# A change to a kernel

A Trainium2 kernel in raw Bass. Each change is traced through the code before it is run; then its result is given, and at the end why.

## The inputs

From the reference program:

~~~python
D_MODEL = 1024
BATCH = 1
SEQ = 256
DEPTH = 1
N_MEM = 256
D_MIX = D_MODEL
HEAD_DIM = 64
NSA_HEADS = 8
NSA_KV_HEADS = 2
NSA_WIDTH = NSA_HEADS * HEAD_DIM
NSA_KV_WIDTH = NSA_KV_HEADS * HEAD_DIM
CONV_WIDTH = D_MIX - NSA_WIDTH
CONV_K = 3
CMP_LEN = 32
CMP_STRIDE = 16
CMP_HIDDEN = 256
SEL_LEN = 64
N_SEL = 16
WINDOW = 512
Q_BLK = 128
ROPE_THETA = 10000.0
XATTN_HEADS = 4
XATTN_HEAD_DIM = D_MODEL // XATTN_HEADS
N_EXPERTS = 32
TOP_K = 4
D_FF = D_MODEL
SWIGLU_LIMIT = 7.0
SWIGLU_ALPHA = 1.702
MOE_BLK = 128
RMS_EPS = 1e-5
NEG_INF = -1e30
FORCED = 1e30
IN_SIZES = (NSA_WIDTH, NSA_KV_WIDTH, NSA_KV_WIDTH, NSA_KV_WIDTH, NSA_KV_WIDTH, NSA_KV_WIDTH, NSA_KV_WIDTH, 3 * NSA_HEADS, CONV_WIDTH, CONV_WIDTH, CONV_WIDTH)
IN_COLS = NSA_WIDTH + 6 * NSA_KV_WIDTH + 3 * NSA_HEADS + 3 * CONV_WIDTH
kernel_name = 'hymba_nsa_shortconv_moe_block'
~~~

The reference program's inputs, by name, type and shape:

~~~text
x: float32 [1, 256, 1024]
mem: float32 [1, 256, 1024]
positions: int32 [1, 256]
g_mix_norm: float32 [1, 1024]
w_mix_in: float32 [1, 1024, 2840]
cmp_pos_k: float32 [1, 32, 64]
cmp_pos_v: float32 [1, 32, 64]
cmp_w1_k: float32 [1, 2048, 256]
cmp_b1_k: float32 [1, 256]
cmp_w2_k: float32 [1, 256, 64]
cmp_w1_v: float32 [1, 2048, 256]
cmp_b1_v: float32 [1, 256]
cmp_w2_v: float32 [1, 256, 64]
conv_w: float32 [1, 3, 512]
g_nsa_out: float32 [1, 512]
g_conv_out: float32 [1, 512]
w_mix_out: float32 [1, 1024, 1024]
g_xattn_norm: float32 [1, 1024]
g_mem_norm: float32 [1, 1024]
w_xq: float32 [1, 1024, 1024]
w_xkv: float32 [1, 1024, 2048]
w_xo: float32 [1, 1024, 1024]
g_moe_norm: float32 [1, 1024]
w_router: float32 [1, 1024, 32]
b_router: float32 [1, 32]
w_gate_up: float32 [1, 32, 1024, 2048]
b_gate_up: float32 [1, 32, 2048]
w_down: float32 [1, 32, 1024, 1024]
b_down: float32 [1, 32, 1024]
g_final: float32 [1024]
~~~

## The kernel

This version passes the check below. Parts that the changes do not touch are left out, as marked.

~~~python
import numpy as np
import concourse.bass as bass
from concourse import mybir
from contextlib import ExitStack
F32 = mybir.dt.float32
F32R = mybir.dt.float32r
BF16 = mybir.dt.bfloat16
I32 = mybir.dt.int32
ALU = mybir.AluOpType
ACT = mybir.ActivationFunctionType
AX = mybir.AxisListType.X
P = 128
BANK = 512
D = 1024
S = 256
T = S // P
KC = D // P
# ... lines 18 to 26 left out
E = 32
FF = 1024
# ... lines 29 to 39 left out
R_MIX, R_XA, R_MEM, R_MOE, R_NSA, R_CNV, R_B1, R_CW, R_POS, R_END, R_XG = 0, 8, 16, 24, 32, 36, 40, 44, 56, 88, 88
def links(eng, default):
    count = {}
    def link(ins, sem=None):
        sem = default if sem is None else sem
# ... lines 45 to 49 left out
def trunk(nc, x, mem, positions, g_mix_norm, w_mix_in, cmp_pos_k, cmp_pos_v, cmp_w1_k, cmp_b1_k,
# ... lines 51 to 54 left out
    with ctx:
        def sb(name, shape, dt=F32):
            return ctx.enter_context(nc.sbuf_tensor(name, shape, dt))
        def sem(name):
            return ctx.enter_context(nc.semaphore(name))
        with ExitStack() as early:
            def parts(name, shape):
                return early.enter_context(nc.sbuf_tensor(name, shape, F32R))
            R_p = parts("R_p", [P, 24576])
            XM_p, MK_p = parts("XM_p", [P, 4096]), parts("MK_p", [P, 2048])
            convT_p = parts("convT_p", [P, 1024])
            A_p, H_p, XMT_p = parts("A_p", [P, 8192]), parts("H_p", [P, T * D]), parts("XMT_p", [P, 4096])
            QK_p = parts("QK_p", [P, 4096])
        R = sb("R", [P, 24576])
        XM = sb("XM", [P, 4096])
        MK = sb("MK", [P, KC, S])
        convT = sb("convT", [P, CC, S])
        A = sb("A", [P, 8192])
        H = sb("H", [P, T, D])
        XMT = sb("XMT", [P, 4096])
        QK = sb("QK", [P, 4096])
        for part, whole in ((QK_p, QK), (R_p, R), (XM_p, XM), (MK_p, MK), (convT_p, convT), (A_p, A), (H_p, H), (XMT_p, XMT)):
# ... lines 77 to 81 left out
        MV = mem_raw
        xtf, mtf = XMT[:, 0:2048], XMT[:, 2048:4096]
        XT = xtf.rearrange("p (k n) -> p k n", k=KC)
        ROW_AT = [(R, R_p, kc * ROWC) for kc in range(6)] + [(R, R_p, 22528), (A, A_p, ROWB * ROWC)]
# ... lines 86 to 89 left out
        w_o2 = R[:, 16384:24576].rearrange("p (h k n) -> p h k n", h=2, k=KC)
        tail = R[:, 16384:24576]
        w_a = A[:, :].rearrange("p (k n) -> p k n", k=KC)
# ... lines 93 to 95 left out
        prm = sb("prm", [P, R_END + KC])
# ... lines 97 to 107 left out
        QA, KA = QK[:, 0:2048], QK[:, 2048:4096]
# ... lines 109 to 130 left out
        xsf = XM[:, 0:2048]
        mkf = MK[:, :, :].rearrange("p a b -> p (a b)")
        x_hi = XS_p[:, :].rearrange("p (k n) -> p k n", k=KC)
        x_lo = XMT_p[:, 0:2048].rearrange("p (k n) -> p k n", k=KC)
        m_hi = XMT_p[:, 2048:4096].rearrange("p (k n) -> p k n", k=KC)
# ... lines 136 to 141 stand in the diff
        def raw(u):
            base, at = unit_raw(u)
            return base[:, at:at + BANK]
        def low(u):
# ... lines 146 to 157 stand in the diff
        u_sb = QA[:, 1024:2048].rearrange("p (t n) -> p t n", t=T)
        b_sb = xsf[:, 0:1024].rearrange("p (t n) -> p t n", t=T)
        conv_y = convT[:]
        sq = QA[:, 0:1024].rearrange("p (t c n) -> p t c n", t=T, c=4)
        early = R[:, 10240:12288]
# ... lines 163 to 186 left out
        U_FIRST = 2
        U_AT = {0: 6, 1: 3, 2: 5, 3: 4, 4: 4, 5: 4, 6: 4}
        U_AHEAD = 5
# ... lines 190 to 199 stand in the diff
        gcl, ucl, sgm, hmf, orow = (A[:, 5632 + 512 * i:6144 + 512 * i] for i in range(5))
        hTm = hmf.rearrange("p (c n) -> p c n", c=4)
        junk = [A[:, 5632:6656], A[:, 6656:7680]]
# ... lines 203 to 238 left out
        def bank(i, n=1):
            return ps[:, i * BANK:(i + n) * BANK]
# ... lines 241 to 243 left out
        pe_unit, act_uhi, dve_ulo = sem("pe_unit"), sem("act_uhi"), sem("dve_ulo")
# ... lines 245 to 249 left out
        ld_c1, ld_out, ld_xv, ld_xk, ld_q2, ld_o2 = (sem("ld_c1"), sem("ld_out"), sem("ld_xv"),
                                                            sem("ld_xk"), sem("ld_q2"), sem("ld_o2"))
        ld_bias, ld_end, ld_gain = sem("ld_bias"), sem("ld_end"), sem("ld_gain")
# ... lines 253 to 255 left out
        act_part, pool_res = sem("act_part"), sem("pool_res")
# ... lines 257 to 261 left out
        act_rows = sem("act_rows")
        dve_rem, act_trig = sem("dve_rem"), sem("act_trig")
# ... lines 264 to 272 stand in the diff
                                                         sem("dve_cp"), sem("pe_cpt"))
# ... lines 274 to 276 left out
        dve_sm = sem("dve_sm")
# ... lines 278 to 283 stand in the diff
        pe_lg, dve_ng, act_gx, dve_g, pe_cnt, dve_flg = (sem("pe_lg"), sem("dve_ng"), sem("act_gx"), sem("dve_g"),
# ... lines 285 to 304 left out
        CNV_GROUP = [(0, 2), (0, 2), (1, 3), (1, 3), (1, 3), (2, 3), (2, 3), (2, 3)]
# ... lines 306 to 311 stand in the diff
            return (FILLS * k + j) % RING
# ... lines 313 to 316 left out
        with nc.Block() as block:
            @block.sync
            def _(sp):
                sp.dma_start(gm_rows[:], g_mix_norm[0].rearrange("(k n) -> k n", n=P)).then_inc(ld_gain, 16)
                for t in range(T):
                    sp.dma_start(H[:, t, :], x_v[:, t, :]).then_inc(ld_x[t], 16)
                for kc in range(KC):
                    base, _, at = ROW_AT[kc]
                    sp.dma_start(base[:, at:at + ROWC], w_mix_in[0, kc * P:(kc + 1) * P, 0:ROWC]).then_inc(ld_row[ROW_GROUP[kc][0]], 16)
# ... lines 326 to 342 left out
                for kc in range(KC):
                    sp.dma_start(w_cnv[:, kc, :], w_mix_in[0, kc * P:(kc + 1) * P, ROWC:ROWC + 3 * CONVW]
                                 ).then_inc(ld_cnv[CNV_GROUP[kc][0]], 16)
                sp.wait_ge(pe_rk, KC)
                sp.dma_start(w_xv, chunked(w_xkv[0, :, D:2 * D])).then_inc(ld_xv, 16)
                for v, w in enumerate((cmp_w1_k, cmp_w1_v)):
                    sp.dma_start(w_c1[:, v, :, :], w[0].rearrange("(m p) n -> p m n", p=P)).then_inc(ld_c1, 16)
                sp.wait_ge(pe_hid, 1)
                sp.dma_start(w_a, chunked(w_xkv[0, :, 0:D])).then_inc(ld_xk, 16)
                sp.wait_ge(pe_unit, UNITS_V)
# ... lines 353 to 356 left out
                sp.dma_start(w_out[:, J:J + CC, :], chunked(w_mix_out[0, NSA:D, :])).then_inc(ld_out, 16)
                sp.wait_ge(pe_kT, 4)
                sp.dma_start(w_a, chunked(w_xq[0])).then_inc(ld_q2, 16)
                sp.wait_ge(pe_ss, 2)
# ... lines 361 to 370 stand in the diff
                    else:
                        f = (j - GU_FILLS) * 4 * P
                        src = w_down[0, e, f:f + 4 * P, :].rearrange("o (p c) n -> p (o c n)", c=4)
                    return sp.dma_start(ring[slot], src)
# ... lines 375 to 386 stand in the diff
                            sp.wait_ge(freed, n - RING + 1)
                        fill(slice(k, k + 1), j, ring_slot(k, j)).then_inc(arrived[ring_slot(k, j)], 16)
                sp.wait_ge(freed, FILLS * (E - 1))
                sp.dma_start(gfin, g_final.rearrange("(a n) -> a n", a=1).to_broadcast([P, D])).then_inc(ld_end, 16)
# ... lines 391 to 400 left out
                for t in range(T):
                    sp.wait_ge(f_out, t + 1)
                    sp.dma_start(out_v[:, t, :], H[:, t, :]).then_inc(st_out, 16)
                sp.wait_ge(st_out, 16 * T)
            @block.gpsimd
            def _(pool):
# ... lines 407 to 421 left out
                def weight_low(i):
                    c = MIX_ORDER[i]
                    pool.wait_ge(act_whi, i + 1)
                    nc.gpsimd.tensor_tensor(wo_lo[:, c, :], w_out[:, c, :], wo_hi[:, c, :], ALU.subtract).then_inc(pool_wlo, 1)
# ... lines 426 to 447 left out
                for n in (2, 1):
                    pool.wait_ge(act_part, 3 - n)
                    link(nc.gpsimd.tensor_tensor(b_raw[0:n * E], b_raw[0:n * E], b_prt[0:n * E], ALU.subtract), pool_res)
            @block.scalar
            def _(act):
                link = links(act, act_seq)
                def root(t, src, junk):
                    link(nc.scalar.activation(junk, src, ACT.Square, accum_out=ss[:, t:t + 1]))
                    return nc.scalar.activation(rst[:, t:t + 1], ss[:, t:t + 1], ACT.Sqrt, bias=eps[:], scale=1.0 / D)
# ... lines 457 to 460 left out
                def x_high(b):
# ... lines 462 to 464 left out
                    for a in range(2):
                        c = 2 * b + a
                        nc.scalar.activation(x_hi[:, c, :], bank(3 + 4 * (b % 2))[:, a * S:(a + 1) * S], ACT.Copy,
                                             scale=gmx[:, c:c + 1]).then_inc(act_xhi, 1)
                def row_high(kc):
                    act.wait_ge(ld_row[ROW_GROUP[kc][0]], 16 * ROW_GROUP[kc][1])
                    if kc >= ROWB:
                        act.wait_ge(pe_rk, kc - ROWB + 1)
                    base, _, at = ROW_AT[kc]
                    for n, w in ((0, BANK), (1, BANK), (2, ROWC - 2 * BANK)):
                        nc.scalar.copy(row_hi[kc % ROWB][:, n * BANK:n * BANK + w], base[:, at + n * BANK:at + n * BANK + w]
                                       ).then_inc(act_rhi, 1)
                def unit_high(u):
                    q, kc = u // KC, u % KC
                    if q < 3:
# ... lines 480 to 490 stand in the diff
                row_high(1)
# ... lines 492 to 495 left out
                for t in range(T):
                    act.wait_ge(ld_x[t], 16)
                    root(t, H[:, t, :], early_junk).then_inc(act_sqrt, 1)
                    row_high(4 + t)
                act.wait_ge(ld_mem, 32)
                for t in range(T):
                    root(2 + t, mem_raw[:, t, :], early_junk).then_inc(act_sqrt, 1)
# ... lines 503 to 512 left out
                def rows_out(t):
                    pr = bank(4 * t, 3)
                    nc.scalar.copy(kraw[:, t], pr[:, NSA:NSA + 768].rearrange("p (k n) -> p k n", k=3)[:, :, 0:P]).then_inc(act_rows, 1)
                    nc.scalar.activation(vrow[:, t, :, :], pr[:, 640:1408].rearrange("p (k n) -> p k n", k=3)[:, :, 0:P],
                                         ACT.Copy, scale=rst[:, t:t + 1]).then_inc(act_rows, 1)
# ... lines 518 to 530 left out
                act.wait_ge(pe_unit, 2 * KC)
                for t in range(T):
                    nc.scalar.activation(u_sb[:, t, :], bank(UNIT_BANKS[1][t]), ACT.Copy, scale=rst[:, t:t + 1]).then_inc(act_cb, 1)
                    unit_high(19 + t)
                def mem_high(b):
                    act.wait_ge(pe_xmT, 4 + b + 1)
                    for a in range(2):
                        c = 2 * b + a
                        nc.scalar.activation(m_hi[:, c, :], bank((0, 4, 2, 6)[b])[:, a * S:(a + 1) * S], ACT.Copy,
                                             scale=prm[:, R_MEM + c:R_MEM + c + 1]).then_inc(act_xhi, 1)
                def taps_first(i):
# ... lines 542 to 545 left out
                    nc.scalar.activation(conv_y[:, i, :], uT, ACT.Copy, scale=prm[:, R_CW + 8 + i:R_CW + 8 + i + 1]).then_inc(act_cy, 1)
# ... lines 547 to 553 left out
                unit_high(23)
# ... lines 555 to 557 left out
                for u in range(24, 28):
                    unit_high(u)
# ... lines 560 to 566 stand in the diff
                for u in range(28, UNITS_X + U_FIRST + U_AHEAD):
                    unit_high(u)
# ... lines 569 to 571 left out
                for c in range(CC):
                    nc.scalar.activation(mix_hi[1][:, c, :], conv_y[:, c, :], ACT.Copy,
                                         scale=prm[:, R_CNV + c:R_CNV + c + 1]).then_inc(act_thi, 1)
                def kv_out(i):
                    q, t = i // T, i % T
                    act.wait_ge(pe_unit, (q + 4) * KC)
                    dst = MV if q < 2 else k_rows
                    nc.scalar.activation(dst[:, t, (q % 2) * BANK:(q % 2 + 1) * BANK], bank(UNIT_BANKS[3 + q][t]), ACT.Copy,
                                         scale=rst[:, 2 + t:3 + t]).then_inc(act_kv, 1)
# ... lines 581 to 598 left out
                def hidden_out():
                    act.wait_ge(pe_hid, 1)
                    nc.scalar.copy(hid, bank(3)[:, 0:CHID]).then_inc(act_hid, 1)
                def hidden_exp():
                    act.wait_ge(dve_hx, 1)
                    nc.scalar.activation(hy, hy, ACT.Exp, scale=-2.0 * 0.7978845608028654).then_inc(act_hs, 1)
# ... lines 605 to 618 left out
                def o_high(t):
                    act.wait_ge(pe_pv, t + 1)
                    o = bank(7 if t == 0 else 3).rearrange("p (j n) -> p j n", j=J)
                    for j in range(J):
                        nc.scalar.activation(mix_hi[0][:, j, t * P:(t + 1) * P], o[:, j, :], ACT.Copy,
                                             scale=prm[:, R_NSA + j:R_NSA + j + 1]).then_inc(act_thi, 1)
# ... lines 625 to 654 left out
                        weight_high(i)
                        i += 1
# ... lines 657 to 669 stand in the diff
                        ins = nc.scalar.activation(XT[:, c, t * P:(t + 1) * P], bank(4 * t + 1)[:, (c - 4) * P:(c - 3) * P],
                                                   ACT.Copy, scale=prm[:, row + c:row + c + 1])
# ... lines 672 to 684 stand in the diff
                    act.wait_ge(dve_m2, t + 1)
                    act.wait_ge(pe_two, TWO["qT", t])
                    for h in range(XH):
                        nc.scalar.activation(P2[:, t, h, :], bank(4 * t + 2, 2)[:, h * S:(h + 1) * S], ACT.Exp,
                                             bias=cnm[:, XH * t + h:XH * t + h + 1], scale=XD ** -0.5,
                                             accum_out=csm[:, XH * t + h:XH * t + h + 1]).then_inc(act_e2, 1)
                second("qT", 1, 5, qo_second(1))
                def pv_second(t):
                    act.wait_ge(pe_two, TWO["pv", t])
                    act.wait_ge(dve_sum2, t + 1)
                    for h in (2, 3):
# ... lines 696 to 711 stand in the diff
                for t in range(T):
                    act.wait_ge(dve_h2, 2 * t + 2)
                    act.wait_ge(pe_two, TWO["oT", t])
                    root(t, H[:, t, :], early_junk).then_inc(act_rt, 1)
                    second_gain("h2T", t, R_MOE)
# ... lines 717 to 720 left out
                nc.scalar.copy(hmf, bank(X_BANK)).then_inc(m_xr, 1)
                def expert(k):
                    act.wait_ge(m_gcl, k + 1)
                    nc.scalar.activation(sgm, gcl, ACT.Sigmoid, scale=ALPHA).then_inc(m_sg, 1)
                    if k + 1 < E:
                        act.wait_ge(m_gath, k + 2)
                        nc.scalar.copy(hmf, bank(X_BANK)).then_inc(m_xr, 1)
                    act.wait_ge(m_tr, k + 1)
                    nc.scalar.copy(hmf, bank(O_BANK)).then_inc(m_hT, 1)
                    act.wait_ge(freed, FILLS * (k + 1))
                    nc.scalar.copy(orow, bank(O_BANK)).then_inc(m_o, 1)
# ... lines 732 to 735 left out
                with act.If(more > 0):
                    with act.Fori(0, ROUNDS - 1) as r:
                        on = act.value_load(flg[0:1, bass.ds(r + 1, 1)], min_val=0, max_val=1)
                        with act.If(on > 0):
                            with act.Fori(0, E) as e:
                                act.wait_ge(g_gath, r * (2 * E) + e * 2 + 1)
                                nc.scalar.copy(hmf, bank(X_BANK)).then_inc(g_sg, 1)
                                act.wait_ge(g_gcl, r * E + e + 1)
                                nc.scalar.activation(sgm, gcl, ACT.Sigmoid, scale=ALPHA).then_inc(g_sg, 1)
                                act.wait_ge(g_tr, r * E + e + 1)
                                nc.scalar.copy(hmf, bank(O_BANK)).then_inc(g_hT, 1)
                                act.wait_ge(g_freed, r * (E * FILLS) + e * FILLS + FILLS + SPARE)
                                nc.scalar.copy(orow, bank(O_BANK)).then_inc(g_o, 1)
# ... lines 749 to 756 left out
            def _(dve):
# ... lines 758 to 762 left out
                def x_low(b):
                    for a in range(2):
                        c = 2 * b + a
                        dve.wait_ge(act_xhi, 2 * b + 2)
                        V.scalar_tensor_tensor(x_lo[:, c, :], bank(3 + 4 * (b % 2))[:, a * S:(a + 1) * S], gmx[:, c:c + 1],
                                               x_hi[:, c, :], ALU.mult, ALU.subtract).then_inc(dve_xlo, 1)
                def row_low(kc):
                    base, part, at = ROW_AT[kc]
                    for n, w in ((0, BANK), (1, BANK), (2, ROWC - 2 * BANK)):
                        dve.wait_ge(act_rhi, 3 * kc + n + 1)
                        V.tensor_tensor(part[:, at + n * BANK:at + n * BANK + w], base[:, at + n * BANK:at + n * BANK + w],
# ... lines 774 to 780 stand in the diff
                row_low(1)
# ... lines 782 to 886 left out
                def conv_low():
                    dve.wait_ge(act_cy, CC + 1)
                    for c in range(CC):
                        dve.wait_ge(act_thi, c + 1)
                        V.scalar_tensor_tensor(mix_lo[1][:, c, :], conv_y[:, c, :], prm[:, R_CNV + c:R_CNV + c + 1],
# ... lines 892 to 898 stand in the diff
                            for g in range(G):
                                V.tensor_tensor(
                                    blk[i * HD:(i + 1) * HD, v, 8 * mh:8 * mh + 8, g * NCMP:(g + 1) * NCMP].rearrange("p m c -> p c m"),
                                    rows[:, g, mh:mh + NCMP, :, i],
# ... lines 903 to 909 stand in the diff
                                             [P, 2, 2, 2 * NCMP]), ALU.add))
# ... lines 911 to 913 left out
                    link(V.tensor_scalar(hy, hy, -50.0, None, ALU.max), dve_hx)
                def hidden_gelu():
                    dve.wait_ge(act_hs, 1)
# ... lines 917 to 1022 left out
                dve.wait_ge(act_sst, 1)
# ... lines 1024 to 1030 stand in the diff
                    dve.wait_ge(pe_two, TWO[what, t])
                    V.tensor_tensor(XT[:, 0:4, t * P:(t + 1) * P], bank(4 * t).rearrange("p (c n) -> p c n", c=4),
                                    prm[:, row:row + 4].unsqueeze(2).to_broadcast([P, 4, P]), ALU.mult).then_inc(dve_two, 1)
                def first(what, t, b, dst):
                    dve.wait_ge(pe_two, TWO[what, t])
                    V.tensor_copy(dst, bank(b)).then_inc(dve_two, 1)
                def reciprocal_root(t, i):
                    dve.wait_ge(act_rt, T * i + t + 1)
# ... lines 1039 to 1044 stand in the diff
                def max2(t):
                    dve.wait_ge(pe_s2, t + 1)
                    c = slice(XH * t, XH * (t + 1))
                    link(V.tensor_reduce(cnm[:, c], bank(4 * t + 2, 2).rearrange("p (h n) -> p h n", h=XH), AX, ALU.max,
                                         negate=True))
                    link(V.tensor_scalar(cnm[:, c], cnm[:, c], XD ** -0.5, None, ALU.mult), dve_m2)
# ... lines 1051 to 1060 stand in the diff
                max2(1)
                def pv_first(t):
# ... lines 1063 to 1065 left out
                    dve.wait_ge(pe_two, TWO["pv", t])
                    V.tensor_tensor(XS[:, t, 0:BANK].rearrange("p (h n) -> p h n", h=2),
# ... lines 1068 to 1079 stand in the diff
                        hn = H[:, t, n * BANK:(n + 1) * BANK]
                        link(V.tensor_tensor(hn, hn, bank(4 * t + 2 + n), ALU.add), dve_h2)
                    first_gain("h2T", t, R_MOE)
# ... lines 1083 to 1203 left out
            def _(pe):
                mm = nc.tensor.matmul
# ... lines 1206 to 1220 left out
                def split_mm(o, hi, lo, whi, wlo, kc):
                    mm(o, hi, whi, start=(kc == 0), stop=False)
                    mm(o, lo, whi, start=False, stop=False)
                    return mm(o, hi, wlo, start=False, stop=(kc == KC - 1))
                def rows(kc):
                    pe.wait_ge(dve_xlo, kc + 1)
                    _, part, at = ROW_AT[kc]
# ... lines 1228 to 1254 left out
                def unit(u):
                    q, kc = u // KC, u % KC
                    hi, lo = (x_hi, x_lo) if q < 3 else (m_hi, m_lo)
# ... lines 1258 to 1261 left out
                    last.then_inc(pe_unit, 1)
# ... lines 1263 to 1297 left out
                        tr(bank(4 * (j // 2))[:, (j % 2) * S + t * P:(j % 2) * S + (t + 1) * P], qrot[:, t, j * P:(j + 1) * P])
# ... lines 1299 to 1305 stand in the diff
                            for i in range(2):
                                last = mm(bank(b)[i * HD:(i + 1) * HD, g * S + t * P:g * S + (t + 1) * P],
                                          src[:, t, 0, g * HD:(g + 1) * HD], ident[:], start=True, stop=True)
                    last.then_inc(pe_cT, 1)
# ... lines 1310 to 1317 left out
                pe.wait_ge(act_qkT, 3)
# ... lines 1319 to 1360 left out
                def hidden():
# ... lines 1362 to 1364 left out
                    for m in range(8):
                        for h in range(2):
                            for v in range(2):
                                q = 64 * h + 32 * v
                                last = mm(bank(3)[q:q + 32, 0:CHID], blk[:, v, 8 * h + m], w_c1[:, v, 8 * h + m, :],
                                          start=(m == 0), stop=(m == 7), skip_group_check=True)
                    last.then_inc(pe_hid, 1)
                def hidden_transposes():
                    pe.wait_ge(act_hid, 1)
                    pe.wait_ge(dve_blk, 19)
# ... lines 1375 to 1381 stand in the diff
                    for g in range(G):
                        for c in range(2):
                            mm(bank(7)[g * HD:(g + 1) * HD, 128:128 + NCMP], w_c2[:, 0, c, :], hT[:, 0, c, g * NCMP:(g + 1) * NCMP],
# ... lines 1385 to 1392 left out
                def cmp_scores():
                    pe.wait_ge(dve_ckv, 2)
                    for t in range(T):
                        for j in range(J):
                            for g in range(G):
                                gp = slice(g * HD, (g + 1) * HD)
                                at = 384 + t * 60 + j * 15
# ... lines 1400 to 1426 left out
                def mix_out(t, part):
                    high, low = mix_hi[part], mix_lo[part]
# ... lines 1429 to 1454 left out
                at = [0, U_FIRST]
# ... lines 1456 to 1459 left out
                for n in range(T * J):
                    lo, hi = at[n + 1], at[n + 2]
# ... lines 1462 to 1484 left out
                    if n == 7:
# ... lines 1486 to 1490 left out
                        mix_out(0, 1).then_inc(pe_mo, 1)
# ... lines 1492 to 1495 left out
                mix_out(1, 1).then_inc(pe_mo, 1)
# ... lines 1497 to 1501 left out
                mix_out(0, 0).then_inc(pe_mo, 1)
                o_sums()
                pe.wait_ge(dve_tlo, CC + 2 * J)
                mix_out(1, 0).then_inc(pe_mo, 1)
                def halves(t):
                    return bank(4 * t), bank(4 * t + 1)
                def eight_transposes(what, t, src):
                    for c in range(KC):
# ... lines 1510 to 1542 stand in the diff
                        for c in range(2):
                            last = mm(bank(4 * t + 2, 2)[:, h * S:(h + 1) * S], qo2[:, t, 2 * h + c, :], KT[:, 2 * h + c, :],
# ... lines 1545 to 1547 left out
                ready("q", 1)
                eight_transposes("qT", 1, XS[:, 1, :])
                scores2(1)
                def p2_transposes(t):
# ... lines 1552 to 1556 left out
                    last.then_inc(pe_two, 1)
                def pv2(t):
                    ready("pT", t)
                    for h in range(XH):
                        for m in range(2):
                            last = mm(bank(4 * t + 2, 2)[:, h * XD:(h + 1) * XD], P2T[:, t, h, m, :],
                                      MV[:, m, h * XD:(h + 1) * XD], start=(m == 0), stop=(m == 1))
                    last.then_inc(pe_two, 1)
                p2_transposes(0)
                pv2(0)
                p2_transposes(1)
# ... lines 1568 to 1584 stand in the diff
                        last = mm(bank(4 * t + 2)[:, 0:E], XT[:, kc, t * P:(t + 1) * P], w_rt[:, kc, :],
                                  start=(kc == 0), stop=(kc == KC - 1))
# ... lines 1587 to 1599 left out
                mm(bank(3)[:, 0:E], tri, gt[:, 0, :], start=True, stop=True).then_inc(pe_cnt, 1)
                mm(bank(7)[:, 0:E], ones[:, 0:1].to_broadcast([P, P]), gt[:, 0, :], start=True, stop=False)
                pe.wait_ge(dve_g, 2)
                mm(bank(7)[:, 0:E], tri, gt[:, 1, :], start=False, stop=True).then_inc(pe_cnt, 1)
# ... lines 1604 to 1754 left out
~~~

## The check

Each version is built for the chip and then run in the instruction-level simulator with its race detector on. The run must end, and the outputs must be finite and agree with the reference within bounds. A version can fail by a data race, a semaphore race, a deadlock, NaN or inf, wrong values, a read of memory that it has not written, or a refusal by the build. The simulator fills memory that was never written with NaN and refuses most reads of bytes that still belong to an earlier tile.

## Change 1, to the kernel above

~~~diff
--- before.py
+++ after.py
@@ -136,6 +136,10 @@
         m_lo = MV_p.rearrange("p (k n) -> p k n", k=KC)
         def unit_raw(u):
             q, kc = u // KC, u % KC
+            if u >= UNITS_O:
+                return R, 16384 + (q - 9) * 4096 + kc * BANK
+            if u >= UNITS:
+                return A, kc * D + (q - 7) * BANK
             if q < 3:
                 return R, 10240 + kc * 3 * CONVW + (0, 2, 1)[q] * CONVW
             return (R if q < 5 else A), kc * D + ((q - 3) % 2) * BANK
@@ -146,12 +150,15 @@
             base, at = unit_raw(u)
             return (R_p if base is R else A_p)[:, at:at + BANK]
         def high(u):
+            if u >= UNITS:
+                at = (12288, 4096)[(u // KC + 1) % 2] + u % KC * BANK
+                return R_p[:, at:at + BANK]
             i = u % 4 if u < UNITS_X else u % HIB
             return (R_p[:, 8192 + i * BANK:8192 + (i + 1) * BANK] if i < 4
                     else XMT_p[:, (i - 4) * BANK:(i - 3) * BANK])
         def slot_free(u):
             return u - 3 if u < UNITS_X + 4 else max(u - HIB + 1, UNITS_X)
-        UNITS_X, UNITS_V, UNITS = 3 * KC, 5 * KC, 7 * KC
+        UNITS_X, UNITS_V, UNITS, UNITS_O = 3 * KC, 5 * KC, 7 * KC, 9 * KC
         UNIT_BANKS = [(3, 7), (2, 6), (1, 5), (3, 7), (2, 6), (2, 6), (2, 6)]
         cvw = convT[:].rearrange("p c n -> p (c n)")
         kraw = cvw[:, 0:768].rearrange("p (t k n) -> p t k n", t=T, k=3)
@@ -190,10 +197,15 @@
         KV_AFTER = {0: 0, 2: 2, 4: 4, 6: 6}
         assert U_FIRST + sum(U_AT.values()) == 4 * KC
         P2 = xsf.rearrange("p (t h n) -> p t h n", t=T, h=XH)
-        qo2 = mtf.rearrange("p (t c n) -> p t c n", t=T, c=KC)
+        qo2 = QA[:, :].rearrange("p (t c n) -> p t c n", t=T, c=KC)
+        h_hi = XMT_p[:, 0:2048].rearrange("p (k n) -> p k n", k=KC)
+        h_lo = XMT_p[:, 2048:4096].rearrange("p (k n) -> p k n", k=KC)
+        o_hi = XMT_p[:, 2048:4096].rearrange("p (t c n) -> p t c n", t=T, c=KC)
+        o_lo = QK_p[:, 2048:4096].rearrange("p (t c n) -> p t c n", t=T, c=KC)
+        sq_junk = [QK[:, 2048 + t * D:2048 + (t + 1) * D] for t in range(T)]
         P2T = xtf.rearrange("p (t h m n) -> p t h m n", t=T, h=XH, m=2)
-        ring = ([QK[:, :]] + [R[:, f * 4096:(f + 1) * 4096] for f in range(4)] + [XM[:, :]]
-                + [R[:, f * 4096:(f + 1) * 4096] for f in (4, 5)] + [A[:, 0:4096], XMT[:, :]])
+        R_slot = [R[:, f * 4096:(f + 1) * 4096] for f in range(6)]
+        ring = [R_slot[0], R_slot[2], A[:, 0:4096], XM[:, :], R_slot[3], R_slot[4], R_slot[1], R_slot[5], QK[:, :], XMT[:, :]]
         BW = 2 * FF + D
         b_raw = A[0:96, 0:BW]
         b_prt = A[0:96, 4096:4096 + BW // 2].bitcast(BF16)
@@ -264,9 +276,9 @@
         dve_cnv, dve_kT = sem("dve_cnv"), sem("dve_kT")
         act_cy = sem("act_cy")
         act_whi, pool_wlo, act_thi, dve_tlo = sem("act_whi"), sem("pool_wlo"), sem("act_thi"), sem("dve_tlo")
-        pe_qkT, act_qkT = sem("pe_qkT"), sem("act_qkT")
+        act_qkT = sem("act_qkT")
         pe_cT, dve_blk = sem("pe_cT"), sem("dve_blk")
-        pe_hid, act_hid, pe_hidT, dve_hx, act_hs, dve_hT = (sem("pe_hid"), sem("act_hid"), sem("pe_hidT"),
+        pe_hid, act_hid, dve_hx, act_hs, dve_hT = (sem("pe_hid"), sem("act_hid"),
                                                            sem("dve_hx"), sem("act_hs"), sem("dve_hT"))
         pe_ckv, dve_ckv = sem("pe_ckv"), sem("dve_ckv")
         pe_cs, dve_cx, act_ce, dve_cp, pe_cpt = (sem("pe_cs"), sem("dve_cx"), sem("act_ce"),
@@ -278,6 +290,7 @@
         pe_pv, act_osq = sem("pe_pv"), sem("act_osq")
         pe_ss, act_sst, pe_mo, dve_h1 = sem("pe_ss"), sem("act_sst"), sem("pe_mo"), sem("dve_h1")
         pe_two, dve_two, act_two = sem("pe_two"), sem("dve_two"), sem("act_two")
+        act_sp, dve_sp = sem("act_sp"), sem("dve_sp")
         act_rt, dve_rt = sem("act_rt"), sem("dve_rt")
         pe_s2, dve_m2, act_e2, dve_sum2 = sem("pe_s2"), sem("dve_m2"), sem("act_e2"), sem("dve_sum2")
         pe_xo, dve_h2 = sem("pe_xo"), sem("dve_h2")
@@ -306,6 +319,8 @@
         TWO = {x: n + 1 for n, x in enumerate([
             ("h1T", 0), ("h1T", 1), ("q", 0), ("qT", 0), ("q", 1), ("qT", 1), ("pT", 0), ("pv", 0),
             ("pT", 1), ("oT", 0), ("pv", 1), ("oT", 1), ("h2T", 0), ("h2T", 1)])}
+        EVICT = {x: n + 1 for n, x in enumerate(x for x in TWO if x[0] not in ("h1T", "oT"))}
+        SPLIT = {("h1T", 0): 0, ("h1T", 1): 2, ("oT", 0): 4, ("oT", 1): 6}
         def chunked(w):
             return w.rearrange("(k p) n -> p k n", p=P)
         def ring_slot(k, j):
@@ -361,10 +376,6 @@
                 sp.wait_ge(pe_mo, 2 * T)
                 for n in range(2):
                     sp.dma_start(w_o2[:, n], chunked(w_xo[0, :, n * BANK:(n + 1) * BANK])).then_inc(ld_o2, 16)
-                sp.wait_ge(pe_two, TWO["q", 1])
-                for part in range(3):
-                    sp.dma_start(b_raw[part * E:(part + 1) * E, 0:2 * FF], b_gate_up[0]).then_inc(ld_bias, 16)
-                    sp.dma_start(b_raw[part * E:(part + 1) * E, 2 * FF:BW], b_down[0]).then_inc(ld_bias, 16)
                 def fill(e, j, slot):
                     if j < GU_FILLS:
                         src = w_gate_up[0, e, j * 2 * P:(j + 1) * 2 * P, :].rearrange("o (p c) n -> p (o c n)", c=2)
@@ -375,12 +386,16 @@
                 for k in range(E):
                     for j in range(FILLS):
                         n = FILLS * k + j
-                        if n == 5:
+                        if n == 2:
+                            sp.wait_ge(pe_two, TWO["q", 1])
+                            for part in range(3):
+                                sp.dma_start(b_raw[part * E:(part + 1) * E, 0:2 * FF], b_gate_up[0]).then_inc(ld_bias, 16)
+                                sp.dma_start(b_raw[part * E:(part + 1) * E, 2 * FF:BW], b_down[0]).then_inc(ld_bias, 16)
+                            sp.wait_ge(act_part, 3)
+                        if n == 3:
                             sp.wait_ge(pe_two, TWO["oT", 1])
-                        if n in (6, 7):
-                            sp.wait_ge(pe_xo, n - 3)
-                        if n == 8:
-                            sp.wait_ge(act_part, 3)
+                        if n in (4, 6):
+                            sp.wait_ge(pe_xo, n // 2 + 1)
                         if n == 9:
                             sp.wait_ge(pe_lg, T)
                         if n >= RING:
@@ -480,11 +495,20 @@
                         act.wait_ge(ld_cnv[CNV_GROUP[kc][0]], 16 * CNV_GROUP[kc][1])
                     elif q < 5:
                         act.wait_ge(ld_xv, 16)
+                    elif q < 7:
+                        act.wait_ge(ld_xk, 16)
+                    elif q < 9:
+                        act.wait_ge(ld_q2, 16)
+                        act.wait_ge(pe_mo, T)
                     else:
-                        act.wait_ge(ld_xk, 16)
-                    if u >= 4:
+                        act.wait_ge(ld_o2, 32)
+                        act.wait_ge(pe_unit, UNITS + q - 8)
+                    if 4 <= u < UNITS:
                         act.wait_ge(pe_unit, slot_free(u))
-                    nc.scalar.copy(high(u), raw(u)).then_inc(act_uhi, 1)
+                    if q in (7, 8):
+                        nc.scalar.activation(high(u), raw(u), ACT.Copy, scale=prm[:, R_XA + kc:R_XA + kc + 1]).then_inc(act_uhi, 1)
+                    else:
+                        nc.scalar.copy(high(u), raw(u)).then_inc(act_uhi, 1)
                 x_high(0)
                 row_high(0)
                 x_high(1)
@@ -560,7 +584,7 @@
                 act.wait_ge(pe_unit, UNITS_X)
                 for t in range(T):
                     nc.scalar.activation(b_sb[:, t, :], bank(UNIT_BANKS[2][t]), ACT.Copy, scale=rst[:, t:t + 1]).then_inc(act_cb, 1)
-                act.wait_ge(pe_qkT, 1)
+                act.wait_ge(pe_cT, 1)
                 nc.scalar.copy(qT[:, 0:2, :].rearrange("p a n -> p (a n)"), bank(0)).then_inc(act_qkT, 1)
                 nc.scalar.copy(qT[:, 2:4, :].rearrange("p a n -> p (a n)"), bank(4)).then_inc(act_qkT, 1)
                 nc.scalar.copy(kT.rearrange("p a n -> p (a n)"), bank(2)).then_inc(act_qkT, 1)
@@ -657,13 +681,21 @@
                 act.wait_ge(pe_ss, 1)
                 nc.scalar.activation(gsr[:, 0:2], bank(3)[:, 0:2], ACT.Sqrt, bias=eps[:], scale=1.0 / CONVW).then_inc(act_sst, 1)
                 pt_out(T * J - 1)
+                for u in range(UNITS, UNITS + 2):
+                    unit_high(u)
                 o_high(1)
                 o_square(1)
+                for u in range(UNITS + 2, UNITS + 4):
+                    unit_high(u)
                 act.wait_ge(pe_ss, 2)
                 nc.scalar.activation(gsr[:, 2:4], bank(2)[:, 0:2], ACT.Sqrt, bias=eps[:], scale=1.0 / NSA).then_inc(act_sst, 1)
                 def second(what, t, b, dst, scale=None):
                     act.wait_ge(pe_two, TWO[what, t])
                     nc.scalar.activation(dst, bank(b), ACT.Copy, scale=1.0 if scale is None else scale).then_inc(act_two, 1)
+                def split_high(what, t, dst):
+                    act.wait_ge(pe_two, TWO[what, t])
+                    for h in range(2):
+                        nc.scalar.copy(dst[:, 4 * h:4 * h + 4, :], bank(4 * t + h).rearrange("p (c n) -> p c n", c=4)).then_inc(act_sp, 1)
                 def second_gain(what, t, row):
                     act.wait_ge(pe_two, TWO[what, t])
                     for c in range(4, KC):
@@ -672,13 +704,19 @@
                     ins.then_inc(act_two, 1)
                 def qo_second(t):
                     return qo2[:, t, 4:8, :].rearrange("p c n -> p (c n)")
+                for u in range(UNITS + 4, UNITS + 8):
+                    unit_high(u)
                 for t in range(T):
                     act.wait_ge(dve_h1, T + t + 1)
-                    root(t, H[:, t, :], mtf[:, t * D:(t + 1) * D]).then_inc(act_rt, 1)
-                    second_gain("h1T", t, R_XA)
+                    root(t, H[:, t, :], sq_junk[t]).then_inc(act_rt, 1)
+                    split_high("h1T", t, h_hi[:, :, t * P:(t + 1) * P])
+                    for u in range(UNITS + 8 + 4 * t, UNITS + 12 + 4 * t):
+                        unit_high(u)
                 act.wait_ge(dve_rt, 1)
                 second("q", 0, 3, XS[:, 0, BANK:D], rst[:, 0:1])
                 second("qT", 0, 1, qo_second(0))
+                for u in range(UNITS_O, UNITS_O + 4):
+                    unit_high(u)
                 act.wait_ge(dve_rt, 2)
                 second("q", 1, 7, XS[:, 1, BANK:D], rst[:, 1:2])
                 def exps2(t):
@@ -696,16 +734,26 @@
                         ins = nc.scalar.activation(XS[:, t, h * XD:(h + 1) * XD], bank(4 * t + 3)[:, (h - 2) * XD:(h - 1) * XD],
                                                    ACT.Copy, scale=csm[:, XH * t + h:XH * t + h + 1])
                     ins.then_inc(act_two, 1)
+                for u in range(UNITS_O + 4, UNITS_O + 8):
+                    unit_high(u)
                 exps2(0)
+                for u in range(UNITS_O + 8, UNITS_O + 10):
+                    unit_high(u)
                 second("pT", 0, 1, P2T[:, 0, 2:4].rearrange("p h m n -> p (h m n)"))
                 exps2(1)
+                for u in range(UNITS_O + 10, UNITS_O + 12):
+                    unit_high(u)
+                pv_second(0)
+                second("pT", 1, 5, P2T[:, 1, 2:4].rearrange("p h m n -> p (h m n)"))
+                for u in range(UNITS_O + 12, UNITS_O + 14):
+                    unit_high(u)
+                split_high("oT", 0, o_hi[:, 0])
+                pv_second(1)
+                for u in range(UNITS_O + 14, UNITS_O + 16):
+                    unit_high(u)
+                split_high("oT", 1, o_hi[:, 1])
                 act.wait_ge(ld_bias, 16 * 6)
                 nc.scalar.copy(b_prt, b_raw).then_inc(act_part, 1)
-                pv_second(0)
-                second("pT", 1, 5, P2T[:, 1, 2:4].rearrange("p h m n -> p (h m n)"))
-                second("oT", 0, 1, qo_second(0))
-                pv_second(1)
-                second("oT", 1, 5, qo_second(1))
                 for n in (2, 1):
                     act.wait_ge(pool_res, 3 - n)
                     nc.scalar.copy(b_prt[0:n * E], b_raw[0:n * E]).then_inc(act_part, 1)
@@ -774,7 +822,11 @@
                                         row_hi[kc % ROWB][:, n * BANK:n * BANK + w], ALU.subtract).then_inc(dve_rlo, 1)
                 def unit_low(u):
                     dve.wait_ge(act_uhi, u + 1)
-                    V.tensor_tensor(low(u), raw(u), high(u), ALU.subtract).then_inc(dve_ulo, 1)
+                    if UNITS <= u < UNITS_O:
+                        V.scalar_tensor_tensor(low(u), raw(u), prm[:, R_XA + u % KC:R_XA + u % KC + 1], high(u),
+                                               ALU.mult, ALU.subtract).then_inc(dve_ulo, 1)
+                    else:
+                        V.tensor_tensor(low(u), raw(u), high(u), ALU.subtract).then_inc(dve_ulo, 1)
                 x_low(0)
                 row_low(0)
                 x_low(1)
@@ -892,7 +944,7 @@
                                                mix_hi[1][:, c, :], ALU.mult, ALU.subtract).then_inc(dve_tlo, 1)
                 def blocks(v):
                     dve.wait_ge(pool_cst, 6)
-                    dve.wait_ge(pe_cT, v + 1)
+                    dve.wait_ge(pe_cT, v + 2)
                     for i in range(2):
                         rows = bank(6 - 2 * v)[i * HD:(i + 1) * HD, :].rearrange("p (g c m i) -> p g c m i", g=G, m=8, i=2)
                         for mh in range(2):
@@ -903,7 +955,7 @@
                                     prm[i * HD:(i + 1) * HD, R_POS + 16 * v + 8 * mh:R_POS + 16 * v + 8 * mh + 8
                                         ].unsqueeze(1).to_broadcast([HD, NCMP, 8]), ALU.add).then_inc(dve_blk, 1)
                 def hidden():
-                    dve.wait_ge(pe_hidT, 1)
+                    dve.wait_ge(pe_hid, 2)
                     link(V.tensor_tensor(hx.rearrange("p (c v n) -> p v c n", v=2, c=2),
                                          bank(7)[:, 0:128].rearrange("p (c v n) -> p v c n", v=2, c=2)[:, :, :, 0:2 * NCMP],
                                          prm[:, R_B1:R_B1 + 4].rearrange("p (v c) -> p v c", v=2).unsqueeze(3).to_broadcast(
@@ -1024,7 +1076,11 @@
                 link(V.reciprocal(gsr[:, 0:2], gsr[:, 0:2]))
                 conv_rows(0)
                 conv_rows(1)
+                for u in range(UNITS, UNITS + 2):
+                    unit_low(u)
                 o_low(1)
+                for u in range(UNITS + 2, UNITS + 4):
+                    unit_low(u)
                 dve.wait_ge(act_sst, 2)
                 link(V.reciprocal(gsr[:, 2:4], gsr[:, 2:4]))
                 def first_gain(what, t, row):
@@ -1039,6 +1095,11 @@
                     link(V.reciprocal(rst[:, t:t + 1], rst[:, t:t + 1]), dve_rt)
                 def qo_first(t):
                     return qo2[:, t, 0:4, :].rearrange("p c n -> p (c n)")
+                def split_low(what, t, high, low):
+                    for h in range(2):
+                        dve.wait_ge(act_sp, SPLIT[what, t] + h + 1)
+                        V.tensor_tensor(low[:, 4 * h:4 * h + 4, :], bank(4 * t + h).rearrange("p (c n) -> p c n", c=4),
+                                        high[:, 4 * h:4 * h + 4, :], ALU.subtract).then_inc(dve_sp, 1)
                 def q_rows(t):
                     dve.wait_ge(pe_two, TWO["q", t])
                     V.tensor_scalar(XS[:, t, 0:BANK], bank(4 * t + 2), rst[:, t:t + 1], None, ALU.mult).then_inc(dve_two, 1)
@@ -1051,10 +1112,17 @@
                 for t in range(T):
                     dve.wait_ge(pe_mo, T + t + 1)
                     add_rows(t, MIX_BANKS[0][t], gsr[:, 2 + t:3 + t], dve_h1)
-                    first_gain("h1T", t, R_XA)
+                    if t == 0:
+                        for u in range(UNITS + 4, UNITS + 8):
+                            unit_low(u)
+                    split_low("h1T", t, h_hi[:, :, t * P:(t + 1) * P], h_lo[:, :, t * P:(t + 1) * P])
                     reciprocal_root(t, 0)
+                    for u in range(UNITS + 8 + 4 * t, UNITS + 12 + 4 * t):
+                        unit_low(u)
                 q_rows(0)
                 first("qT", 0, 0, qo_first(0))
+                for u in range(UNITS_O, UNITS_O + 4):
+                    unit_low(u)
                 q_rows(1)
                 first("qT", 1, 4, qo_first(1))
                 max2(0)
@@ -1068,12 +1136,20 @@
                                     bank(4 * t + 2).rearrange("p (h n) -> p h n", h=2),
                                     csm[:, XH * t:XH * t + 2].unsqueeze(2).to_broadcast([P, 2, XD]), ALU.mult
                                     ).then_inc(dve_two, 1)
+                for u in range(UNITS_O + 4, UNITS_O + 10):
+                    unit_low(u)
                 first("pT", 0, 0, P2T[:, 0, 0:2].rearrange("p h m n -> p (h m n)"))
+                for u in range(UNITS_O + 10, UNITS_O + 12):
+                    unit_low(u)
                 pv_first(0)
                 first("pT", 1, 4, P2T[:, 1, 0:2].rearrange("p h m n -> p (h m n)"))
-                first("oT", 0, 0, qo_first(0))
+                for u in range(UNITS_O + 12, UNITS_O + 14):
+                    unit_low(u)
+                split_low("oT", 0, o_hi[:, 0], o_lo[:, 0])
                 pv_first(1)
-                first("oT", 1, 4, qo_first(1))
+                for u in range(UNITS_O + 14, UNITS_O + 16):
+                    unit_low(u)
+                split_low("oT", 1, o_hi[:, 1], o_lo[:, 1])
                 for t in range(T):
                     for n in range(2):
                         dve.wait_ge(pe_xo, 2 * t + n + 1)
@@ -1299,7 +1375,7 @@
                 for kd in range(2):
                     for t in range(T):
                         last = tr(bank(2)[:, kd * S + t * P:kd * S + (t + 1) * P], krot[:, t, 1 + kd, :])
-                last.then_inc(pe_qkT, 1)
+                last.then_inc(pe_cT, 1)
                 def cmp_transposes(b, src):
                     for g in range(G):
                         for t in range(T):
@@ -1375,7 +1451,7 @@
                     for c in range(2):
                         last = mm(bank(7)[:, c * 64:(c + 1) * 64], hid[:, c * P:(c + 1) * P], fold.rearrange("p v n -> p (v n)"),
                                   start=True, stop=True)
-                    last.then_inc(pe_hidT, 1)
+                    last.then_inc(pe_hid, 1)
                 def cmp_kv():
                     pe.wait_ge(dve_hT, 1)
                     pe.wait_ge(ld_misc, 64)
@@ -1510,33 +1586,31 @@
                         last = tr(bank(4 * t + c // 4)[:, (c % 4) * P:(c % 4 + 1) * P], src[:, c * P:(c + 1) * P])
                     last.then_inc(pe_two, 1)
                 def ready(what, t):
-                    pe.wait_ge(dve_two, TWO[what, t])
-                    pe.wait_ge(act_two, TWO[what, t])
-                def half_rows(t, n, lhs, w):
+                    pe.wait_ge(dve_two, EVICT[what, t])
+                    pe.wait_ge(act_two, EVICT[what, t])
+                def half_rows(what, t, n):
                     for c in range(KC):
-                        last = mm(bank(4 * t + 2 + n), lhs(c), w(c, n), start=(c == 0), stop=(c == KC - 1))
+                        u = (UNITS if what == "h1T" else UNITS_O) + n * KC + c
+                        if c % 4 == 0:
+                            pe.wait_ge(dve_sp, SPLIT[what, t] + c // 4 + 1)
+                        if t == 0:
+                            pe.wait_ge(dve_ulo, u + 1)
+                        if what == "h1T":
+                            hi, lo = h_hi[:, c, t * P:(t + 1) * P], h_lo[:, c, t * P:(t + 1) * P]
+                        else:
+                            hi, lo = o_hi[:, t, c, :], o_lo[:, t, c, :]
+                        last = split_mm(bank(4 * t + 2 + n), hi, lo, high(u), low(u), c)
                     return last
-                def wq(c, n):
-                    return w_a[:, c, n * BANK:(n + 1) * BANK]
-                def wo(c, n):
-                    return w_o2[:, n, c, :]
-                def ht(t):
-                    return lambda c: XT[:, c, t * P:(t + 1) * P]
-                def ot(t):
-                    return lambda c: qo2[:, t, c, :]
                 pe.wait_ge(dve_h1, T + 1)
                 eight_transposes("h1T", 0, H[:, 0, :])
-                ready("h1T", 0)
-                pe.wait_ge(ld_q2, 16)
-                half_rows(0, 0, ht(0), wq)
+                half_rows("h1T", 0, 0)
                 pe.wait_ge(dve_h1, T + 2)
                 eight_transposes("h1T", 1, H[:, 1, :])
-                half_rows(0, 1, ht(0), wq).then_inc(pe_two, 1)
-                ready("h1T", 1)
-                half_rows(1, 0, ht(1), wq)
+                half_rows("h1T", 0, 1).then_inc(pe_two, 1)
+                half_rows("h1T", 1, 0).then_inc(pe_unit, 1)
                 ready("q", 0)
                 eight_transposes("qT", 0, XS[:, 0, :])
-                half_rows(1, 1, ht(1), wq).then_inc(pe_two, 1)
+                half_rows("h1T", 1, 1).then_inc(pe_two, 1)
                 def scores2(t):
                     ready("qT", t)
                     for h in range(XH):
@@ -1568,17 +1642,14 @@
                 ready("pv", 0)
                 eight_transposes("oT", 0, XS[:, 0, :])
                 pv2(1)
-                pe.wait_ge(ld_o2, 32)
-                ready("oT", 0)
-                half_rows(0, 0, ot(0), wo).then_inc(pe_xo, 1)
+                half_rows("oT", 0, 0).then_inc(pe_xo, 1)
                 ready("pv", 1)
                 eight_transposes("oT", 1, XS[:, 1, :])
-                half_rows(0, 1, ot(0), wo).then_inc(pe_xo, 1)
-                ready("oT", 1)
-                half_rows(1, 0, ot(1), wo).then_inc(pe_xo, 1)
+                half_rows("oT", 0, 1).then_inc(pe_xo, 1)
+                half_rows("oT", 1, 0).then_inc(pe_xo, 1)
                 pe.wait_ge(dve_h2, 2)
                 eight_transposes("h2T", 0, H[:, 0, :])
-                half_rows(1, 1, ot(1), wo).then_inc(pe_xo, 1)
+                half_rows("oT", 1, 1).then_inc(pe_xo, 1)
                 def router(t):
                     ready("h2T", t)
                     for kc in range(KC):
~~~

### Trace

1. The diff in order.
- `unit_raw`, `high`, `UNITS_O`: new units 56..71 (raw A) and 72..87 (raw R 16384..24575), highs at R 12288 or R 4096.
- Views: `qo2` to QA; `h_hi`/`h_lo` in XMT; `o_hi` in XMT 2048+, `o_lo` in QK 2048+; `sq_junk` in QK 2048+; `ring` reordered.
- Semaphores: `pe_qkT` into `pe_cT`, `pe_hidT` into `pe_hid`; new `act_sp`, `dve_sp`; tables `EVICT`, `SPLIT`.
- SP: bias loads move to n == 2; gates at n = 2, 3, 4, 6, 9.
- ACT and DVE: `unit_high`/`unit_low` for 56..87, `split_high`/`split_low`, bias part later.
- PE: `half_rows` becomes a split product with new waits; one new increment of `pe_unit`.

2. Unit geometry. KC = 8, UNITS = 56, UNITS_O = 72. Unit 56: q = 7, raw A 0..511, high R 12288. Unit 64: q = 8, raw A 512..1023, high R 4096. Unit 72: q = 9, raw R 16384, high `(12288, 4096)[10 % 2]` = 12288. Unit 80: q = 10, raw R 20480, high R 4096. Unit 87 ends at R 24575, high ending at 8191. The raws agree with `w_a` ("p (k n)", D per chunk) and `w_o2` (h, k, n). No index leaves its tensor.

3. Merged semaphores. Does one wait accept the wrong increment? `pe_cT` goes 1 (q/k transposes), then 2 and 3 (cmp transposes); ACT waits 1 and `blocks(v)` waits `v + 2`. `pe_hid` goes 1 (`hidden`), then 2 (`hidden_transposes`), and DVE `hidden` waits 2. All increments sit on matmuls; the Trainium skill states that matmuls start and complete in program order. Closed.

4. `EVICT` drops h1T and oT: q0 = 1, qT0 = 2, q1 = 3, qT1 = 4, pT0 = 5, pv0 = 6, pT1 = 7, pv1 = 8, h2T = 9, 10. DVE increments in that order, since `split_low` uses `dve_sp`. ACT does the same: q0, qT0, q1, qT1, pT0, pv0, pT1, pv1, h2T. `SPLIT` is 0, 2, 4, 6 and each split adds two. The counts agree.

5. Split hand-over. `split_high` reads bank 4t+h and increments `act_sp`; `split_low` waits `SPLIT + h + 1`, so DVE enters bank 4t+h only after ACT left it. PE waits `SPLIT + c // 4 + 1` on `dve_sp`; `c` 0..3 reads columns 0..3 of the first half. Bank 0 is rewritten by qT 0 only after `ready("q", 0)`, and `q_rows(0)` follows both h1T `split_low` calls on DVE. Closed.

6. First product. PE runs transposes h1T 0 (`pe_two` 1), then `half_rows("h1T", 0, 0)` waiting `dve_ulo` 57..64. ACT makes highs 56, 57, then 58, 59, then 60..63; DVE makes the lows in the same order. `half_rows("h1T", 0, 1)` needs `dve_ulo` up to 72. Units 64..67 follow the t = 0 split and 68..71 the t = 1 split, which needs `pe_two` 2 from transposes issued earlier. PE's `dve_h1` T + 2 comes from `add_rows(1)`, behind lows 64..67 only. No cycle.

7. Early waits on ACT. Unit 56 waits `ld_q2` and `pe_mo` 2. SP issues that load after `pe_kT` 4. `mix_out(1, 1)` is printed after the head loop and before the two NSA-part products, so waiting on it ahead of `o_high(1)` closes no cycle visible here. Its own waits are partly left out.

8. `sq_junk[0]` is written after `dve_h1` 3, which follows `pe_mo` 3, while `mix_out(1, 0)` may still run. Does that product read QK 2048..4095? The placement of `mix_hi[0]` and `mix_lo[0]` is left out, so this stays undecided.

9. Ring. n = 0, 1 fill R 0 and R 8192 after `pe_mo` 4. n = 2 fills A 0..4095 after `pe_two` 5 (last read of the q weights) and `act_part` 3. n = 3 fills XM after oT 1. n = 4 waits `pe_xo` 3, the last n = 0 half, which covers R 12288 and, at n = 5, R 16384. n = 6 waits `pe_xo` 4, covering R 4096, R 20480 and `o_lo` in QK at n = 8. n = 9 waits `pe_lg` 2 for XMT. Ten slots, as before. The chain to `act_part` 3 needs `ld_o2`, issued earlier, and no later fill. Closed.

10. Reuse of the high buffers. Units 72..87 overwrite the highs of 56..71 under `act.wait_ge(pe_unit, UNITS + q - 8)`. For q = 9 that is 56 + 1 = 57; for q = 10 it is 56 + 2 = 58. Which increments bring `pe_unit` there? `unit(u)` ends with `last.then_inc(pe_unit, 1)`, one per unit, 56 in total; `kv_out` confirms this scale with `(q + 4) * KC`, up to 56.

11. The diff adds only `half_rows("h1T", 1, 0).then_inc(pe_unit, 1)`, giving 57. That meets q = 9: R 12288 has then been read for both t. The other half is `half_rows("h1T", 1, 1).then_inc(pe_two, 1)`, with no `pe_unit`. Could another line supply the 58th? New PE calls are all in the diff: `half_rows("h1T", 0, 1)` increments `pe_two` and the oT halves increment `pe_xo`. Unchanged omitted lines belong to a program whose largest printed `pe_unit` target is 56, and one of them incrementing it further has no printed sign.

12. Following the stop. ACT does 72..79 (q = 9), then `exps2(0)`, then `unit_high(80)`. 80 // 8 = 10, so it waits for 58 while the count stays at 57. ACT never reaches `second("pT", 0, ...)`. DVE passes lows 76..79, then `unit_low(80)` waits `act_uhi` 81 and stops. PE may finish the P2 transposes for t = 0, but `pv2(0)` starts with `ready("pT", 0)`, needing `dve_two` and `act_two` 5, so PE stops too. SP waits at n = 2 for `act_part` 3, which ACT would supply later. Every engine the experts need is stuck.

13. Is the wait perhaps skipped? `q < 9` is false for q = 10 and the `else` branch is unconditional. The `4 <= u < UNITS` test guards only the old slot wait. Nothing skips it.

14. Weighing. The missing 58th increment holds on every schedule, by the printed counts. The `sq_junk` placement is met earlier but is only possible, on unseen layout. Splits, evictions, ring gates and merged semaphores closed. The forecast is a hang at ACT's `unit_high(80)`.

Verdict before the run: it deadlocks (chance of passing: 5 in 100).

### Result

The version deadlocked.

~~~text
DeadlockException: Deadlock detected!
simulate(): machine quiescent with 20 timeline(s) still parked — deadlock:
  core 0 I-118: parked on SemWait { wait: SyncWait { sync_type: semaphore, id: 139, ant_name: Some("act_part"), wait_mode: sem_ge_imm, wait_value: Some(3), wait_reg: None }, receive_overhead_ns: 0 }
  core 0 I-1190: parked on SemWait { wait: SyncWait { sync_type: semaphore, id: 106, ant_name: Some("pe_unit"), wait_mode: sem_ge_imm, wait_value: Some(58), wait_reg: None }, receive_overhead_ns: 8 }
  core 0 I-2259: parked on SemWait { wait: SyncWait { sync_type: semaphore, id: 107, ant_name: Some("act_uhi"), wait_mode: sem_ge_imm, wait_value: Some(81), wait_reg: None }, receive_overhead_ns: 7 }
  core 0 I-4344: parked on SemWait { wait: SyncWait { sync_type: semaphore, id: 189, ant_name: Some("dve_two"), wait_mode: sem_ge_imm, wait_value: Some(5), wait_reg: None }, receive_overhead_ns: 12 }
  core 0 I-643: parked on SemWait { wait: SyncWait { sync_type: semaphore, id: 188, ant_name: Some("pe_two"), wait_mode: sem_ge_imm, wait_value: Some(11), wait_reg: None }, receive_overhead_ns: 35 }
[cut]
~~~

## Trying a fix

Steps 10 to 12 found this fault. ACT, in `unit_high(80)`, is parked on `pe_unit` 58; only 57 increments come. DVE's `act_uhi` 81 and PE's `dve_two` 5 follow. The repair must wait for `half_rows("h1T", 1, 1)`, which already signals `pe_two` 5, `TWO["q", 1]`. The message is cut.

~~~diff
--- before.py
+++ after.py
@@ -503,5 +503,8 @@
                     else:
                         act.wait_ge(ld_o2, 32)
-                        act.wait_ge(pe_unit, UNITS + q - 8)
+                        if q == 9:
+                            act.wait_ge(pe_unit, UNITS + 1)
+                        else:
+                            act.wait_ge(pe_two, TWO["q", 1])
                     if 4 <= u < UNITS:
                         act.wait_ge(pe_unit, slot_free(u))
~~~

The `pe_two` increment for `("q", 1)` sits on the last matmul of `half_rows("h1T", 1, 1)`, the last product that reads the highs in R 4096 to 8191, so units 80 to 87 overwrite them safely. PE reaches it without any of those units, and the later ACT, DVE and PE orders show no cycle. The remaining risk is a race: `sq_junk` or the new highs may overlap operands of `mix_out(1, 0)`, whose placement is left out. A pass is likelier than not. Chance of passing: 82 in 100.

The patched version passed the check.

The run confirms that the wait for q = 10 can be met and that the check finds no race in the version; the patched version was not run on a chip. The patch cures the fault: the wait still follows the last read of R 4096 to 8191. It gives up no overlap, because `second("q", 1, 7, ...)` already made ACT wait for `TWO["q", 1]`. The forecast's worry about `sq_junk` and the new highs did not come true.

## Why change 1 failed

A wait for at least a count can end only if the increments that can reach it sum to at least that count. This follows from the code, so a chip would hang too; the Trainium skill's page on debugging hangs lists unsatisfiable semaphore waits as a cause. Before the change, `half_rows` read `w_a` and `w_o2` directly, so no high buffer was reused there and no such wait was needed.

The trace in hindsight. The forecast was right, and by the true cause. Steps 10 and 11 decided it, and step 12 followed the stop correctly.
Step 6 is false in "behind lows 64..67 only": DVE also runs lows 60..63 and the t = 0 `split_low` before `add_rows` for t = 1. The conclusion stands.
Step 11 rested on left-out lines for any further `pe_unit` increment; the result settles that none arrives. Step 7's doubt is settled, since ACT passed those waits. Step 8's doubt about `sq_junk` concerns lines that the patched version keeps unchanged, and it passed with the race detector on.

To carry over. When one wait formula serves several reuse groups of a buffer, compute its threshold for every group and count the increments that can reach it. Check that the increment that completes each wait comes with the last read of its group, or is ordered after that read.
